# A change to a kernel

A Trainium2 kernel in Tile for eight cores. Each change is traced through the code before it is run; then its result is given, and at the end why.

## The inputs

From the reference program:

~~~python
D_MODEL = 1024
BATCH = 1
SEQ = 1024
DEPTH = 2
CHUNK = 64
LEFT_CHUNKS = 8
BAND = LEFT_CHUNKS + 1
ATTN_HEAD_DIM = 64
ATTN_HEADS = D_MODEL // ATTN_HEAD_DIM
MAX_REL = 256
DN_HEAD_DIM = 128
DN_HEADS = D_MODEL // DN_HEAD_DIM
DN_WIDTH = DN_HEADS * DN_HEAD_DIM
CONV_K = 4
D_FF = 4 * D_MODEL
EPS = 1e-6
N_MIXERS = 2
N_ATTN_LAYERS = (DEPTH + 1) // 2
N_DN_LAYERS = DEPTH // 2
kernel_name = "hybrid_chunk_attn_gated_deltanet_encoder"
_drawn_inputs = setup_float32
def setup_float32(seed: int = 0) -> dict:
    key = jax.random.key(0)
    ks = jax.random.split(key, 18)
    f32 = jnp.float32
    def nrm(k, shape, fan_in, gain=1.0):
        return jax.random.normal(k, shape, f32) * (gain * fan_in ** -0.5)
    def gains(k, shape):
        return 1.0 + 0.02 * jax.random.normal(k, shape, f32)
    NA, NB = N_ATTN_LAYERS, N_DN_LAYERS
    x = jax.random.normal(ks[0], (BATCH, SEQ, D_MODEL), f32)
    attn_norm = gains(ks[1], (NA, D_MODEL))
    attn_w_qkv = nrm(ks[2], (NA, D_MODEL, 3 * D_MODEL), D_MODEL)
    attn_rel_bias = 0.1 * jax.random.normal(ks[3], (NA, ATTN_HEADS, 2 * MAX_REL + 1), f32)
    attn_w_o = nrm(ks[4], (NA, D_MODEL, D_MODEL), D_MODEL)
    dn_norm = gains(ks[5], (NB, D_MODEL))
    dn_w_in = nrm(ks[6], (NB, D_MODEL, 4 * DN_WIDTH + 2 * DN_HEADS), D_MODEL)
    dn_conv_w = nrm(ks[7], (NB, CONV_K, 3 * DN_WIDTH), CONV_K)
    dn_a_log = jnp.log(jax.random.uniform(ks[8], (NB, DN_HEADS), f32, 1.0, 16.0))
    dt = jnp.exp(jax.random.uniform(ks[9], (NB, DN_HEADS), f32,
                                    math.log(1e-3), math.log(1e-1)))
    dn_dt_bias = dt + jnp.log(-jnp.expm1(-dt))
    dn_head_norm = gains(ks[10], (NB, DN_HEAD_DIM))
    dn_w_o = nrm(ks[11], (NB, DN_WIDTH, D_MODEL), DN_WIDTH)
    mlp_norm = gains(ks[12], (DEPTH, D_MODEL))
    mlp_w_up = nrm(ks[13], (DEPTH, D_MODEL, D_FF), D_MODEL)
    mlp_w_down = nrm(ks[14], (DEPTH, D_FF, D_MODEL), D_FF, gain=0.5)
    final_norm = gains(ks[15], (D_MODEL,))
    return {"x": x, "attn_norm": attn_norm, "attn_w_qkv": attn_w_qkv,
            "attn_rel_bias": attn_rel_bias, "attn_w_o": attn_w_o,
            "dn_norm": dn_norm, "dn_w_in": dn_w_in, "dn_conv_w": dn_conv_w,
            "dn_a_log": dn_a_log, "dn_dt_bias": dn_dt_bias, "dn_head_norm": dn_head_norm,
            "dn_w_o": dn_w_o, "mlp_norm": mlp_norm, "mlp_w_up": mlp_w_up,
            "mlp_w_down": mlp_w_down, "final_norm": final_norm}
def setup_float32(seed=0):
    import zlib
    import numpy as np
    out = dict(_drawn_inputs(seed))
    spreads = {}
    factors = {'attn_norm': 8.0,
     'attn_rel_bias': 5.131,
     'dn_norm': 3.475,
     'dn_head_norm': 16.223,
     'mlp_norm': 3.303,
     'final_norm': 8.173}
    for name, (base, spread) in spreads.items():
        noise = np.random.default_rng([zlib.crc32(name.encode()), seed]).standard_normal(out[name].shape)
        drawn = base * np.exp(spread * noise) if base else spread * noise
        out[name] = __import__('jax').numpy.asarray(drawn.astype(out[name].dtype))
    for name, factor in factors.items():
        out[name] = (out[name] * factor).astype(out[name].dtype)
    return out
def setup_inputs():
    return {k: jnp.asarray(v).astype(jnp.bfloat16) for k, v in setup_float32(0).items()}
~~~

## The kernel

This version passes the check below. Parts that the changes do not touch are left out, as marked.

~~~python
import concourse.bass as bass
import concourse.tile as tile
from concourse import mybir
_N = 8
_AX = ("core_a", "core_b", "hbm")
BF = mybir.dt.bfloat16
F16 = mybir.dt.float16
F32 = mybir.dt.float32
AF = mybir.ActivationFunctionType
ALU = mybir.AluOpType
X = mybir.AxisListType.X
NEG = -1.0e30
EPS = 1e-6
def input_shard_spec():
    return {
        "attn_rel_bias": (None, _AX, None),
        "dn_a_log": (None, _AX),
        "dn_dt_bias": (None, _AX),
    }
def kernel(tc, ins, outs):
    nc = tc.nc
    out = outs[0]
    pid = nc.sync.partition_id()
    P = 128
    GROUPS = [list(range(_N))]
# ... lines 26 to 28 left out
    RING = 8
    cpool = tc.alloc_tile_pool(name="const", bufs=1)
    wpool = tc.alloc_tile_pool(name="wring", bufs=RING)
    def ctile(shape, dt, name, bufs=1, tag=None):
        return cpool.tile(shape, dt, name=name, tag=tag or name, bufs=bufs)
    nc.scalar.preload_act_table_set("natural_log_exp_and_others")
    last_dma = [None]
    def wload(kind, layer, c):
        t = wpool.tile([P, 4096], BF, name="wchunk", tag="wchunk")
# ... lines 38 to 55 left out
    identB = ctile([P, P], BF, "identB")
# ... lines 57 to 67 left out
    ap_ = tc.alloc_tile_pool(name="attn", bufs=1)
    def atile(shape, dt, name, bufs=1):
        return ap_.tile(shape, dt, name=name, tag=name, bufs=bufs)
    pa = tc.alloc_tile_pool(name="psA", bufs=1, space=bass.MemoryType.PSUM)
    def pstile(shape, dt, tag, bufs):
        return pa.tile(shape, dt, name=tag, tag=tag, bufs=bufs)
    def warm(ps, rhs, n):
        for _ in range(n):
            nc.tensor.matmul(ps, lhsT=warmB[:, 0:P], rhs=rhs, start=True, stop=True)
# ... lines 77 to 80 left out
    def load_x(t):
        nc.sync.dma_start(out=x_sb[t][:], in_=x_in[t * P:(t + 1) * P, :])
    def load_wq(w):
        nc.sync.dma_start(out=wq_raw[:, w, :, :],
                          in_=wqkv_in[:, bass.ds(pid * P + w * 1024, P)].rearrange("(b p) n -> p b n", p=P))
# ... lines 86 to 91 left out
    def load_bias():
        for h in range(2):
            src = relsb[0:1, h, 129:130]
            src = bass.AP(tensor=src.tensor, offset=src.offset, ap=[list(src.ap[0]), [1, P], [1, 640]])
            nc.sync.dma_start(out=Fb[:, h, :], in_=src)
        nc.gpsimd.memset(Fb[0:64, :, 0:64], NEG)
        nc.gpsimd.memset(Fb[64:128, :, 576:640], NEG)
# ... lines 99 to 119 left out
    wdn = ctile([P, 8, 514], F16, "wdn")
    ab2 = ctile([P, 2], BF, "ab2")
# ... lines 122 to 140 left out
    V = atile([P, 8, P], F16, "V")
# ... lines 142 to 144 left out
    o_all = ctile([P, 1024], BF, "o_all")
    ssq = atile([P, 8], F32, "ssq")
    rs8 = atile([P, 8], F32, "rs8")
    def transpose_tile(t):
        junk = atile([P, 1024], BF, "junk", 2)
        nc.scalar.activation(out=junk[:], in_=x_sb[t][:], func=AF.Square, accum_out=ssq[:, t:t + 1])
        tp = pstile([P, 8, P], BF, "m", 4)
        for b in range(8):
            nc.tensor.transpose(tp[:, b, :], x_sb[t][:, b * P:(b + 1) * P], identB[:])
        nc.vector.tensor_copy(hT[t // 4][:, :, (t % 4) * P:(t % 4 + 1) * P], tp[:])
    def vec_prep():
        vps = pstile([P, 1024], BF, "m", 4)
        nc.tensor.transpose(vps[:, 0:8], rowsA[:], identB[0:8, 0:8])
        nc.vector.tensor_copy(vecA[:], vps[:, 0:8])
        for w in (1, 0, 2):
            (nc.gpsimd if w == 2 else nc.vector).tensor_tensor(
                out=wq[:, w, :, :], in0=wq_raw[:, w, :, :], in1=vecA[:].unsqueeze(2).to_broadcast([P, 8, P]),
                op=ALU.mult)
    def vec_rest():
        vps = pstile([P, 1024], BF, "m", 4)
        nc.tensor.transpose(vps[:, 0:37], rows[0:37, :], identB[0:37, 0:37])
        nc.vector.tensor_copy(vecs[:, 0:37], vps[:, 0:37])
    def stats(i):
        sl = slice(4 * i, 4 * i + 4)
        nc.scalar.activation(out=rs8[:, sl], in_=ssq[:, sl], func=AF.Ln, scale=1.0 / 1024, bias=epsc[:])
        nc.scalar.activation(out=rs8[:, sl], in_=rs8[:, sl], func=AF.Exp, scale=-0.5)
        D = atile([P, 4, P], F32, "D", 2)
        (nc.gpsimd if i else nc.vector).tensor_tensor(out=D[:], in0=identF[:].unsqueeze(1).to_broadcast([P, 4, P]),
                                in1=rs8[:, sl].unsqueeze(2).to_broadcast([P, 4, P]), op=ALU.mult)
        ps = pstile([P, 512], F32, "m", 4)
        nc.tensor.matmul(ps[:], lhsT=onesF[:], rhs=D[:].rearrange("p a b -> p (a b)"), start=True, stop=True)
        rb = atile([P, 512], F32, "rb", 2)
        nc.scalar.copy(rb[:], ps[:])
        return rb
# ... lines 179 to 194 left out
        for hf in range(2):
# ... lines 196 to 205 left out
    def scores(t, h):
        kb0 = max(0, t - 4)
        n = t - kb0 + 1
        S = pstile([P, 1024], F32, "s", 2)
# ... lines 210 to 224 left out
    def flip(t, h, Pm):
        n = t - max(0, t - 4) + 1
        tp = pstile([P, 8, P], F16, "m", 4)
        for i in range(n):
            nc.tensor.transpose(tp[:, i, :], Pm[:, i * P:(i + 1) * P], identH[:])
        PT = atile([P, 5, P], F16, "PT", 3)
        nc.vector.tensor_copy(PT[:, 0:n, :], tp[:, 0:n, :])
        return PT
    ops, o_tok = {}, {}
    def values(t, h, PT, rr):
        kb0 = max(0, t - 4)
        n = t - kb0 + 1
        if h == 0:
            ops[t] = pstile([P, P], F32, "m", 4)
            o_tok[t] = atile([P, P], BF, "o_tok", 2)
        sl = slice(h * 64, h * 64 + 64)
        for i in range(n):
            nc.tensor.matmul(ops[t][:, sl], lhsT=PT[:, i, :], rhs=V[:, kb0 + i, sl], start=(i == 0), stop=(i == n - 1))
        nc.scalar.mul(o_tok[t][:, sl], ops[t][:, sl], rr[:])
    def collect(t):
        tp = pstile([P, P], BF, "m", 4)
        nc.tensor.transpose(tp[:], o_tok[t][:], identB[:])
        nc.vector.tensor_copy(o_all[:, t * P:(t + 1) * P], tp[:])
# ... lines 248 to 293 left out
    def a2a(dst, src):
        with tc.collective(replica_groups=GROUPS, shared_outs=[dst], sems=1) as cc:
            (recv,) = cc.sems
            cc.remote_dma_broadcast_einops(dst, src, remote_sem=recv, rearrange="R p (S t) -> S p R t")
            return cc.wait_inc(recv, 16, acquire=[dst])
    oT = ctile([P, 8, P], BF, "oT")
    a2a(oT[:], o_all[:])
    pb = tc.alloc_tile_pool(name="psB", bufs=8, space=bass.MemoryType.PSUM, reuse_waits="tile")
    def bank(shape=None, dt=F32):
        return pb.tile(shape or [P, 512], dt, name="bk", tag="bk", bufs=8)
    wps = bank()
    warm(wps[:], o_all[:, 512:1024], 8)
    def out_proj(wt, oT_, resT, vm, nm_):
        xnT = ctile([P, 8, P], F32, nm_ + "T")
        xwT = ctile([P, 8, P], BF, nm_ + "w")
        sq = ctile([P, 8, P], BF, nm_ + "sq")
        for g in range(2):
            sl = slice(g * 4, g * 4 + 4)
            ps = bank([P, 4, P])
            for cb in range(4):
                c = g * 4 + cb
                for f in range(8):
                    nc.tensor.matmul(ps[:, cb, :], lhsT=wt[f // 4][:, f % 4, c * P:(c + 1) * P], rhs=oT_[:, f, :],
                                     start=(f == 0), stop=(f == 7))
            nc.vector.tensor_tensor(out=xnT[:, sl, :], in0=ps[:], in1=resT[:, sl, :], op=ALU.add)
            nc.vector.tensor_tensor(out=xwT[:, sl, :], in0=xnT[:, sl, :],
                                    in1=vm[:, sl].unsqueeze(2).to_broadcast([P, 4, P]), op=ALU.mult)
            nc.scalar.square(sq[:, sl, :], xnT[:, sl, :])
        return xnT, xwT, sq
    def mlp_up(layer, xwT, r2=None):
        aT = ctile([P, 32, P], BF, "aT")
        for c in range(8):
            if c >= len(up_t[layer]):
                up_t[layer].append(wload("up", layer, c))
            wt = up_t[layer][c]
            ps = bank([P, 4, P])
            for f in range(4):
                for b in range(8):
                    nc.tensor.matmul(ps[:, f, :], lhsT=wt[:, b, f * P:(f + 1) * P], rhs=xwT[:, b, :],
                                     start=(b == 0), stop=(b == 7))
            r = ctile([P, 4, P], BF, "relu", 3)
            nc.scalar.activation(out=r[:], in_=ps[:], func=AF.Relu)
            r_ = r
            if r2 is not None:
                r_ = ctile([P, 4, P], BF, "relu2", 2)
                nc.gpsimd.tensor_tensor(out=r_[:], in0=r[:], in1=r2[:].unsqueeze(1).to_broadcast([P, 4, P]),
                                        op=ALU.mult)
            nc.vector.tensor_tensor(out=aT[:, c * 4:(c + 1) * 4, :], in0=r[:], in1=r_[:], op=ALU.mult)
        return aT
    x1T, x1w, sq1 = out_proj(wo_t, oT, xT, v_m0, "x1")
    ssp = bank([P, P])
    for b in range(8):
        nc.tensor.matmul(ssp[:], lhsT=onesB[:], rhs=sq1[:, b, :], start=(b == 0), stop=(b == 7))
    r2 = ctile([P, P], F32, "r2")
    nc.vector.tensor_scalar(out=r2[:], in0=ssp[:], scalar1=1.0 / 1024, scalar2=EPS, op0=ALU.mult, op1=ALU.add)
    nc.vector.reciprocal(r2[:], r2[:])
    aT = mlp_up(0, x1w, r2)
    yb = [bank([P, 4, P]) for _ in range(2)]
    dts_ = [wload("down", 0, c) for c in range(8)]
    order = [(c, f, cb) for c in range(6) for f in range(4) for cb in range(8)]
    order += [(c, f, qd * 2 + cb) for qd in range(4) for c in (6, 7) for f in range(4) for cb in range(2)]
    x2T = ctile([P, 8, P], F32, "x2T")
    sq2 = ctile([P, 8, P], BF, "x1sq")
    ssp = bank([P, P])
    def x2_quarter(qd):
        sl = slice(qd * 2, qd * 2 + 2)
        nc.vector.tensor_tensor(out=x2T[:, sl, :], in0=yb[qd // 2][:, (qd % 2) * 2:(qd % 2) * 2 + 2, :],
                                in1=x1T[:, sl, :], op=ALU.add)
        nc.scalar.square(sq2[:, sl, :], x2T[:, sl, :])
    def x2_stat(qd):
        for b in range(2 * qd, 2 * qd + 2):
            nc.tensor.matmul(ssp[:], lhsT=onesB[:], rhs=sq2[:, b, :], start=(b == 0), stop=(b == 7))
    for n_, (c, f, cb) in enumerate(order):
        ff = c * 4 + f
        nc.tensor.matmul(yb[cb // 4][:, cb % 4, :], lhsT=dts_[c][:, f, cb * P:(cb + 1) * P], rhs=aT[:, ff, :],
                         start=(ff == 0 and cb % 4 == 0), stop=(ff == 31), skip_group_check=True)
        if n_ >= 192 and n_ % 16 == 15:
            x2_quarter((n_ - 192) // 16)
            if n_ >= 224:
                x2_stat((n_ - 224) // 16)
    x2_stat(2)
    x2_stat(3)
    rd = ctile([P, P], F32, "rd")
    nc.scalar.activation(out=rd[:], in_=ssp[:], func=AF.Ln, scale=1.0 / 1024, bias=epsc[:])
    nc.scalar.activation(out=rd[:], in_=rd[:], func=AF.Exp, scale=-0.5)
    hown = [ctile([P, 4, P], BF, "hown%d" % g) for g in range(2)]
    for g in range(2):
        sl = slice(g * 4, g * 4 + 4)
        nc.vector.tensor_tensor(out=hown[g][:], in0=x2T[:, sl, :],
                                in1=rd[:].unsqueeze(1).to_broadcast([P, 4, P]), op=ALU.mult)
    dp = tc.alloc_tile_pool(name="dn", bufs=1, reuse_waits="tile")
    def dtile(shape, dt, name, bufs=1):
        return dp.tile(shape, dt, name=name, tag=name, bufs=bufs)
# ... lines 387 to 390 left out
    jgt = dtile([P, P], BF, "jgt")
    nc.gpsimd.tensor_tensor(out=jgt[:], in0=jge[:], in1=identB[:], op=ALU.subtract)
    utF = dtile([P, P], F32, "utF")
    nc.gpsimd.tensor_copy(utF[:], jge[:])
# ... lines 395 to 400 left out
    nc.gpsimd.memset(blk[:, 7, :], 1.0)
    nc.gpsimd.tensor_copy(blk[:, 0, :], identB[:])
    for l in range(1, 7):
        b = 1 << l
# ... lines 405 to 414 left out
    half = dtile([P, 8], F32, "half")
# ... lines 416 to 419 left out
    for w in range(3):
        p_ = dtile([P, 1027], BF, "pr%d" % w)
        nc.gpsimd.memset(p_[:, 0:3], 0.0)
        pr.append(p_)
    hg = [dtile([P, 8, 4, P], BF, "hg%d" % g) for g in range(2)]
    with tc.collective(replica_groups=GROUPS, shared_outs=[t[:] for t in hg], sems=2) as cc:
        for g in range(2):
            cc.remote_dma_broadcast_einops(hg[g][:], hown[g][:], remote_sem=cc.sems[g], repeat="R p b t -> S p R b t")
        for g in range(2):
            agw = cc.wait_inc(cc.sems[g], 16, acquire=[hg[g][:]])
    wps = bank()
    warm(wps[:], hown[0][:].rearrange("p a b -> p (a b)"), 24)
    def wload_late(*a):
        t = wload(*a)
        tc.add_manual_dep(last_dma[0].ins, agw.ins.name,
                          mybir.DependencyInfo(mybir.DependencyClass.Sync, mybir.DependencyReason.DATA),
                          reason="gather first")
        return t
    wo2 = [wload_late("wo2", 0, c) for c in range(2)]
    up_t[1] = [wload_late("up", 1, c) for c in range(RING - 2)]
    zs = ctile([P, 8, P], BF, "zs", tag="x1w")
    ab = dtile([P, 8, 2], F32, "ab")
    def zab(q):
        zps = bank([P, 2, 130])
        for k in range(2):
            for b in range(8):
                nc.tensor.matmul(zps[:, k, :], lhsT=hg[b // 4][:, 2 * q + k, b % 4, :], rhs=wdn[:, b, 384:514],
                                 start=(b == 0), stop=(b == 7))
        nc.vector.tensor_copy(ab[:, 2 * q:2 * q + 2, :], zps[:, :, 128:130])
        nc.scalar.copy(zs[:, 2 * q:2 * q + 2, :], zps[:, :, 0:128])
    for q in range(4):
        zab(q)
    abf = dtile([P, 2], F32, "abf")
    nc.vector.tensor_copy(abf[:], ab2[:])
    nega = dtile([P, 1], F32, "nega")
    nc.scalar.activation(out=nega[:], in_=abf[:, 0:1], func=AF.Exp)
    nc.vector.tensor_scalar(out=nega[:], in0=nega[:], scalar1=-1.0, scalar2=None, op0=ALU.mult)
    av = dtile([P, 8], F32, "av")
    nc.vector.tensor_scalar(out=av[:], in0=ab[:, :, 0], scalar1=abf[:, 1:2], scalar2=None, op0=ALU.add)
    aneg = dtile([P, 8], F32, "aneg")
    nc.vector.scalar_tensor_tensor(out=aneg[:], in0=av[:], scalar=-1.0, in1=av[:], op0=ALU.mult, op1=ALU.min)
    nc.scalar.activation(out=aneg[:], in_=aneg[:], func=AF.Exp)
    nc.scalar.activation(out=aneg[:], in_=aneg[:], func=AF.Ln, bias=1.0)
    nc.vector.scalar_tensor_tensor(out=av[:], in0=av[:], scalar=0.0, in1=aneg[:], op0=ALU.max, op1=ALU.add)
    g = dtile([P, 8], F32, "g")
    nc.vector.tensor_scalar(out=g[:], in0=av[:], scalar1=nega[:], scalar2=None, op0=ALU.mult)
    beta = dtile([P, 8], F32, "beta")
    nc.scalar.activation(out=beta[:], in_=ab[:, :, 1], func=AF.Exp, scale=-1.0)
    nc.vector.tensor_scalar(out=beta[:], in0=beta[:], scalar1=1.0, scalar2=None, op0=ALU.add)
    nc.vector.reciprocal(beta[:], beta[:])
    gcc = dtile([P, 8], F32, "gcc")
    dti = dtile([P, 8, P], BF, "dti")
    egr = dtile([P, 8, P], BF, "egr")
    gl = dtile([P, 8], F32, "gl")
    egc = dtile([P, 8], F32, "egc")
    kdc = dtile([P, 8], F32, "kdc")
    egl = dtile([P, 8], F32, "egl")
    def decay():
        gps = bank([P, 512])
        nc.tensor.matmul(gps[:, 0:8], lhsT=utF[:], rhs=g[:], start=True, stop=True)
        nc.vector.tensor_copy(gcc[:], gps[:, 0:8])
        yield
        for hf in range(2):
            sl = slice(hf * 4, hf * 4 + 4)
            ps = bank([P, 4, P])
            for k in range(4):
                c = hf * 4 + k
                nc.tensor.matmul(ps[:, k, :], lhsT=g[:, c:c + 1].to_broadcast([P, P]), rhs=utF[:], start=True, stop=True)
            nc.vector.tensor_copy(gl[:, sl], ps[:, :, P - 1])
            nc.scalar.activation(out=egr[:, sl, :], in_=ps[:], func=AF.Exp)
            dif = ctile([P, 4, P], F32, "dif", tag="xT")
            for k in range(4):
                c = hf * 4 + k
                nc.vector.scalar_tensor_tensor(out=dif[:, k, :], in0=ps[:, k, :], scalar=gcc[:, c:c + 1], in1=mcap[:],
                                               op0=ALU.subtract, op1=ALU.min)
            nc.scalar.activation(out=dti[:, sl, :], in_=dif[:], func=AF.Exp)
            yield
        nc.scalar.activation(out=egc[:], in_=gcc[:], func=AF.Exp)
        nc.vector.tensor_tensor(out=kdc[:], in0=gl[:], in1=gcc[:], op=ALU.subtract)
        nc.scalar.activation(out=kdc[:], in_=kdc[:], func=AF.Exp)
        nc.scalar.activation(out=egl[:], in_=gl[:], func=AF.Exp)
        yield
    G = 4
    T = 256
    o_dn = ctile([P, 1024], BF, "o_dn", tag="o_all")
    St = [None]
    W2 = [P, 2, P]
    def zgate(q):
        sl = slice(2 * q, 2 * q + 2)
        zt = dtile(W2, BF, "zt", 2)
        nc.scalar.activation(out=zt[:], in_=zs[:, sl, :], func=AF.Tanh, scale=0.5)
        nc.vector.scalar_tensor_tensor(out=zs[:, sl, :], in0=zt[:], scalar=1.0, in1=zs[:, sl, :], op0=ALU.add,
                                       op1=ALU.mult)
    def group(gi):
        ch = slice(2 * gi, 2 * gi + 2)
        s2 = [None] * 3
        sqr = [None] * 3
        for w in (1, 0, 2):
            ps = bank(W2)
            for b in range(8):
                nc.tensor.matmul(ps[:], lhsT=wdn[:, b, w * P:(w + 1) * P], rhs=hg[b // 4][:, ch, b % 4, :], start=(b == 0), stop=(b == 7))
            nc.scalar.copy(pr[w][:, 3 + gi * T:3 + (gi + 1) * T].rearrange("p (a t) -> p a t", a=2), ps[:])
            yield
        for w in (1, 0, 2):
            ps = bank([P, T])
            for j in range(4):
                nc.tensor.matmul(ps[:], lhsT=cdiag[:, w, j, :], rhs=pr[w][:, gi * T + j:gi * T + j + T],
                                 start=(j == 0), stop=(j == 3))
            th = dtile([P, T], BF, "th", 4)
            nc.scalar.activation(out=th[:], in_=ps[:], func=AF.Tanh, scale=0.5)
            s2[w] = dtile([P, T], BF, "s2_%d" % w, 4)
            nc.vector.scalar_tensor_tensor(out=s2[w][:], in0=th[:], scalar=1.0, in1=ps[:], op0=ALU.add, op1=ALU.mult)
            if w < 2:
                sqr[w] = dtile([P, T], BF, "sqr%d" % w, 3)
                nc.scalar.square(sqr[w][:], s2[w][:])
            yield
        qs, ks, vs = s2
        skp = bank([P, 4])
        for w in (1, 0):
            for k in range(2):
                nc.tensor.matmul(skp[:, w * 2 + k:w * 2 + k + 1], lhsT=sqr[w][:, k * P:(k + 1) * P],
                                 rhs=onesB[:, 0:1], start=True, stop=True)
        skh = dtile([P, 4], F32, "skh", 2)
        nc.vector.tensor_scalar(out=skh[:], in0=skp[:], scalar1=4 * EPS, scalar2=None, op0=ALU.add)
        r2c = dtile([P, 4], F32, "r2c", 2)
        nc.vector.reciprocal(r2c[:], skh[:])
        sc = dtile([P, 2], F32, "sc", 4)
        nc.vector.tensor_tensor(out=sc[:], in0=beta[:, ch], in1=r2c[:, 2:4], op=ALU.mult)
        nsc = dtile([P, 2], F32, "nsc", 4)
        nc.vector.tensor_scalar(out=nsc[:], in0=sc[:], scalar1=-1.0, scalar2=None, op0=ALU.mult)
        srt = dtile([P, 4], F32, "srt", 4)
        nc.gpsimd.tensor_tensor(out=srt[:], in0=skh[:], in1=half[:, 0:4], op=ALU.pow)
        vsc = dtile([P, 2], F32, "vsc", 4)
        nc.vector.tensor_scalar(out=vsc[:], in0=srt[:, 2:4], scalar1=0.5, scalar2=None, op0=ALU.mult)
        fq = dtile([P, 2], F32, "fq", 4)
        nc.vector.scalar_tensor_tensor(out=fq[:], in0=srt[:, 0:2], scalar=DNS, in1=r2c[:, 0:2], op0=ALU.mult,
                                       op1=ALU.mult)
        ps = bank([P, 2, 2, P])
        for k in range(2):
            ksl = slice(k * P, (k + 1) * P)
            nc.tensor.matmul(ps[:, 0, k, :], lhsT=ks[:, ksl], rhs=ks[:, ksl], start=True, stop=True)
            nc.tensor.matmul(ps[:, 1, k, :], lhsT=ks[:, ksl], rhs=qs[:, ksl], start=True, stop=True)
        NT = dtile(W2, BF, "NT", 4)
        for k in range(2):
            nc.vector.scalar_tensor_tensor(out=NT[:, k, :], in0=ps[:, 0, k, :], scalar=sc[:, k:k + 1],
                                           in1=dti[:, 2 * gi + k, :], op0=ALU.mult, op1=ALU.mult)
        mt = dtile(W2, BF, "mt", 4)
        nc.vector.tensor_tensor(out=mt[:], in0=NT[:], in1=lm[:, 0, :].unsqueeze(1).to_broadcast(W2), op=ALU.mult)
        Y = dtile(W2, BF, "Y", 4)
        nc.vector.tensor_tensor(out=Y[:], in0=identB[:].unsqueeze(1).to_broadcast(W2), in1=mt[:], op=ALU.subtract)
        cts = []
        for l in range(1, 7):
            ct = dtile(W2, BF, "ct", 18)
            nc.gpsimd.tensor_tensor(out=ct[:], in0=NT[:], in1=lm[:, l, :].unsqueeze(1).to_broadcast(W2), op=ALU.mult)
            cts.append(ct)
        qkT = dtile(W2, BF, "qkT", 4)
        nc.vector.tensor_tensor(out=qkT[:], in0=ps[:, 1, :, :], in1=dti[:, ch, :], op=ALU.mult)
        yield
        ps = bank(W2, BF)
        for k in range(2):
            nc.tensor.transpose(ps[:, k, :], Y[:, k, :], identB[:])
        Xm = dtile(W2, BF, "X", 4)
        nc.vector.tensor_copy(Xm[:], ps[:])
        ps = bank([P, 4, P], BF)
        for k in range(2):
            nc.tensor.transpose(ps[:, k, :], vs[:, k * P:(k + 1) * P], identB[:])
            nc.tensor.transpose(ps[:, 2 + k, :], ks[:, k * P:(k + 1) * P], identB[:])
        rhs = dtile([P, 2, 2 * P], BF, "rhs", 4)
        kd = dtile(W2, BF, "kd", 4)
        for k in range(2):
            c = 2 * gi + k
            nc.scalar.mul(rhs[:, k, 0:P], ps[:, k, :], vsc[:, k:k + 1])
            nc.scalar.mul(rhs[:, k, P:2 * P], ps[:, 2 + k, :], egc[:, c:c + 1])
            nc.scalar.mul(kd[:, k, :], ps[:, 2 + k, :], kdc[:, c:c + 1])
        qeg = dtile(W2, BF, "qeg", 4)
        nc.gpsimd.tensor_tensor(out=qeg[:], in0=qs[:].rearrange("p (c t) -> p c t", c=2), in1=egr[:, ch, :],
                                op=ALU.mult)
        eglI = dtile(W2, BF, "eglI", 4)
        nc.gpsimd.tensor_tensor(out=eglI[:], in0=identB[:].unsqueeze(1).to_broadcast(W2),
                                in1=egl[:, ch].unsqueeze(2).to_broadcast(W2), op=ALU.mult)
        yield
        zgate(gi)
        yield
        for l in range(1, 7):
            b = 1 << l
            ct = cts[l - 1]
            ps = bank(W2)
            for k in range(2):
                nc.tensor.matmul(ps[:, k, :], lhsT=ct[:, k, :], rhs=Xm[:, k, :], start=True, stop=True)
            T1 = dtile(W2, BF, "T1", 6)
            nc.scalar.copy(T1[:], ps[:])
            yield
            ps = bank([P, 2, 2, 64])
            Xv = Xm[:].rearrange("p c (n two b) -> p (c n) two b", two=2, b=b)
            Yv = Y[:].rearrange("p c (n two b) -> p (c n) two b", two=2, b=b)
# ... lines 615 to 624 left out
                                        in1=ps[:, 0, :, :].rearrange("p c (n b) -> p (c n) b", b=b), op=ALU.subtract)
            nc.vector.tensor_tensor(out=Yv[:, :, 1, :], in0=Yv[:, :, 1, :],
                                    in1=ps[:, 1, :, :].rearrange("p c (n b) -> p (c n) b", b=b), op=ALU.subtract)
            yield
        ps = bank([P, 2, 2 * P])
        for k in range(2):
            nc.tensor.matmul(ps[:, k, :], lhsT=Y[:, k, :], rhs=rhs[:, k, :], start=True, stop=True)
        uw = dtile([P, 2, 2 * P], BF, "uw", 4)
        for k in range(2):
            nc.scalar.mul(uw[:, k, P:2 * P], ps[:, k, P:2 * P], nsc[:, k:k + 1])
            nc.vector.tensor_scalar(out=uw[:, k, 0:P], in0=ps[:, k, 0:P], scalar1=sc[:, k:k + 1], scalar2=None,
                                    op0=ALU.mult)
        yield
        ps = bank([P, 2, 2, P])
        for k in range(2):
            nc.tensor.matmul(ps[:, 0, k, :], lhsT=identB[:], rhs=eglI[:, k, :], start=True, stop=False)
            nc.tensor.matmul(ps[:, 0, k, :], lhsT=uw[:, k, P:2 * P], rhs=kd[:, k, :], start=False, stop=True)
        for k in range(2):
            nc.tensor.matmul(ps[:, 1, k, :], lhsT=identB[:], rhs=qeg[:, k, :], start=True, stop=False)
            nc.tensor.matmul(ps[:, 1, k, :], lhsT=uw[:, k, P:2 * P], rhs=qkT[:, k, :], start=False, stop=True)
        AQ = dtile([P, 2, 2, P], BF, "AQ", 4)
        nc.vector.tensor_copy(AQ[:, 0], ps[:, 0])
        nc.scalar.copy(AQ[:, 1], ps[:, 1])
        yield
        ob = bank(W2)
        for k in range(2):
            c = 2 * gi + k
            S0 = St[-1]
            if c < 7:
                ps = bank([P, P])
                nc.tensor.matmul(ps[:], lhsT=kd[:, k, :], rhs=uw[:, k, 0:P], start=True, stop=(c == 0))
                if c > 0:
                    nc.tensor.matmul(ps[:], lhsT=AQ[:, 0, k, :], rhs=S0[:], start=False, stop=True)
                S = dtile([P, P], BF, "St", 4)
                nc.vector.tensor_copy(S[:], ps[:])
                St.append(S)
            nc.tensor.matmul(ob[:, k, :], lhsT=qkT[:, k, :], rhs=uw[:, k, 0:P], start=True, stop=(c == 0))
            if c > 0:
                nc.tensor.matmul(ob[:, k, :], lhsT=AQ[:, 1, k, :], rhs=S0[:], start=False, stop=True)
        so = dtile([P, 2], F32, "so", 2)
        for k in range(2):
            jk = dtile([P, P], BF, "jk", 2)
            nc.scalar.activation(out=jk[:], in_=ob[:, k, :], func=AF.Square, accum_out=so[:, k:k + 1])
        yield
        nc.vector.tensor_tensor(out=so[:], in0=so[:], in1=fq[:], op=ALU.mult)
        nc.vector.tensor_tensor(out=so[:], in0=so[:], in1=fq[:], op=ALU.mult)
        nc.vector.tensor_scalar(out=so[:], in0=so[:], scalar1=1.0 / 128, scalar2=EPS, op0=ALU.mult, op1=ALU.add)
        nc.gpsimd.tensor_tensor(out=so[:], in0=so[:], in1=mhalf[:, 0:2], op=ALU.pow)
        fo = dtile([P, 2], F32, "fo", 2)
        nc.vector.scalar_tensor_tensor(out=fo[:], in0=so[:], scalar=0.5, in1=fq[:], op0=ALU.mult, op1=ALU.mult)
        yield
        ps = bank(W2, BF)
        for k in range(2):
            og = dtile([P, P], BF, "og", 3)
            nc.vector.scalar_tensor_tensor(out=og[:], in0=ob[:, k, :], scalar=fo[:, k:k + 1],
                                           in1=zs[:, 2 * gi + k, :], op0=ALU.mult, op1=ALU.mult)
            nc.tensor.transpose(ps[:, k, :], og[:], identB[:])
        nc.scalar.mul(o_dn[:, gi * T:(gi + 1) * T].rearrange("p (c t) -> p c t", c=2), ps[:], v_hn)
    live = [decay()]
    step = 0
    while step == 0 or live or step < SKEW * G:
        if step % SKEW == 0 and step // SKEW < G:
            live.insert(0, group(step // SKEW))
        live = [it for it in live if next(it, 0) is None]
        step += 1
    oT2 = ctile([P, 8, P], BF, "oT")
    a2a(oT2[:], o_dn[:])
    wps = bank()
    warm(wps[:], o_dn[:, 512:1024], 8)
    nc.scalar.preload_act_table_set("natural_log_exp_and_others")
    dp.release()
    x3T, x3w, sq3 = out_proj(wo2, oT2, x2T, v_m1, "x1")
    ssp = bank([P, 1])
    for b in range(8):
        nc.tensor.matmul(ssp[:], lhsT=sq3[:, b, :], rhs=onesB[:, 0:1], start=(b == 0), stop=(b == 7))
    rc = ctile([P, 1], F32, "rc")
    nc.vector.tensor_scalar(out=rc[:], in0=ssp[:], scalar1=1.0 / 1024, scalar2=EPS, op0=ALU.mult, op1=ALU.add)
    nc.vector.reciprocal(rc[:], rc[:])
    x3 = ctile([P, 1024], F32, "x3", tag="xT")
    for g_ in range(2):
        ps = bank([P, 512])
        for cb in range(4):
            nc.tensor.transpose(ps[:, cb * P:(cb + 1) * P], x3T[:, g_ * 4 + cb, :], identF[:])
        nc.vector.tensor_copy(x3[:, g_ * 512:(g_ + 1) * 512], ps[:])
    aT = mlp_up(1, x3w)
    yb = [bank([P, 512]) for _ in range(2)]
    for c in range(8):
        wt = wload("down", 1, c)
# ... lines 713 to 718 left out
    for g_ in range(2):
        sl = slice(g_ * 512, (g_ + 1) * 512)
        nc.vector.scalar_tensor_tensor(out=x3[:, sl], in0=yb[g_][:], scalar=rc[:], in1=x3[:, sl], op0=ALU.mult,
                                       op1=ALU.add)
        jk = ctile([P, 512], BF, "relu", 3)
        nc.scalar.activation(out=jk[:], in_=x3[:, sl], func=AF.Square, accum_out=s4[:, g_:g_ + 1])
    r4 = ctile([P, 1], F32, "r4")
    nc.vector.tensor_tensor(out=r4[:], in0=s4[:, 0:1], in1=s4[:, 1:2], op=ALU.add)
    nc.scalar.activation(out=r4[:], in_=r4[:], func=AF.Ln, scale=1.0 / 1024, bias=epsc[:])
    nc.scalar.activation(out=r4[:], in_=r4[:], func=AF.Exp, scale=-0.5)
    yo = ctile([P, 1024], BF, "yo", tag="x_own")
    fp = tc.alloc_tile_pool(name="fin", bufs=1)
    every = [fp.tile([P, 8, 512], BF, name="every%d" % i) for i in range(2)]
    for g_ in range(2):
        sl = slice(g_ * 512, (g_ + 1) * 512)
        nc.vector.scalar_tensor_tensor(out=yo[:, sl], in0=x3[:, sl], scalar=r4[:], in1=wf[:, sl], op0=ALU.mult,
                                       op1=ALU.mult)
    with tc.collective(replica_groups=GROUPS, shared_outs=[e[:] for e in every], sems=2) as cc:
        for g_ in range(2):
            cc.remote_dma_broadcast_einops(every[g_][:], yo[:, g_ * 512:(g_ + 1) * 512], remote_sem=cc.sems[g_],
# ... lines 739 to 745 left out
    wpool.release()
    cpool.release()
DNS = 128.0 ** -0.5
SKEW = 6
~~~

## The check

Each version is built for the chip and then run in the instruction-level simulator with its race detector on. The run must end, and the outputs must be finite and agree with the reference within bounds. A version can fail by a data race, a semaphore race, a deadlock, NaN or inf, wrong values, a read of memory that it has not written, or a refusal by the build. The simulator fills memory that was never written with NaN and refuses most reads of bytes that still belong to an earlier tile. Tile gives a tile its slot at its first write; tiles of one tag take their slots in the order in which the code first writes them, while other ready work may be reordered; a deadlock over slots is found when the kernel is built.

## Change 1, to the kernel above

~~~diff
--- before.py
+++ after.py
@@ -439,34 +439,12 @@
     up_t[1] = [wload_late("up", 1, c) for c in range(RING - 2)]
     zs = ctile([P, 8, P], BF, "zs", tag="x1w")
     ab = dtile([P, 8, 2], F32, "ab")
-    def zab(q):
-        zps = bank([P, 2, 130])
-        for k in range(2):
-            for b in range(8):
-                nc.tensor.matmul(zps[:, k, :], lhsT=hg[b // 4][:, 2 * q + k, b % 4, :], rhs=wdn[:, b, 384:514],
-                                 start=(b == 0), stop=(b == 7))
-        nc.vector.tensor_copy(ab[:, 2 * q:2 * q + 2, :], zps[:, :, 128:130])
-        nc.scalar.copy(zs[:, 2 * q:2 * q + 2, :], zps[:, :, 0:128])
-    for q in range(4):
-        zab(q)
     abf = dtile([P, 2], F32, "abf")
-    nc.vector.tensor_copy(abf[:], ab2[:])
     nega = dtile([P, 1], F32, "nega")
-    nc.scalar.activation(out=nega[:], in_=abf[:, 0:1], func=AF.Exp)
-    nc.vector.tensor_scalar(out=nega[:], in0=nega[:], scalar1=-1.0, scalar2=None, op0=ALU.mult)
     av = dtile([P, 8], F32, "av")
-    nc.vector.tensor_scalar(out=av[:], in0=ab[:, :, 0], scalar1=abf[:, 1:2], scalar2=None, op0=ALU.add)
     aneg = dtile([P, 8], F32, "aneg")
-    nc.vector.scalar_tensor_tensor(out=aneg[:], in0=av[:], scalar=-1.0, in1=av[:], op0=ALU.mult, op1=ALU.min)
-    nc.scalar.activation(out=aneg[:], in_=aneg[:], func=AF.Exp)
-    nc.scalar.activation(out=aneg[:], in_=aneg[:], func=AF.Ln, bias=1.0)
-    nc.vector.scalar_tensor_tensor(out=av[:], in0=av[:], scalar=0.0, in1=aneg[:], op0=ALU.max, op1=ALU.add)
     g = dtile([P, 8], F32, "g")
-    nc.vector.tensor_scalar(out=g[:], in0=av[:], scalar1=nega[:], scalar2=None, op0=ALU.mult)
     beta = dtile([P, 8], F32, "beta")
-    nc.scalar.activation(out=beta[:], in_=ab[:, :, 1], func=AF.Exp, scale=-1.0)
-    nc.vector.tensor_scalar(out=beta[:], in0=beta[:], scalar1=1.0, scalar2=None, op0=ALU.add)
-    nc.vector.reciprocal(beta[:], beta[:])
     gcc = dtile([P, 8], F32, "gcc")
     dti = dtile([P, 8, P], BF, "dti")
     egr = dtile([P, 8, P], BF, "egr")
@@ -474,53 +452,80 @@
     egc = dtile([P, 8], F32, "egc")
     kdc = dtile([P, 8], F32, "kdc")
     egl = dtile([P, 8], F32, "egl")
+    nc.vector.tensor_copy(abf[:], ab2[:])
+    nc.scalar.activation(out=nega[:], in_=abf[:, 0:1], func=AF.Exp)
+    nc.vector.tensor_scalar(out=nega[:], in0=nega[:], scalar1=-1.0, scalar2=None, op0=ALU.mult)
+    G = 4
+    T = 256
+    o_dn = ctile([P, 1024], BF, "o_dn", tag="o_all")
+    St = [None]
+    W2 = [P, 2, P]
     def decay():
+        aps = bank([P, 8, 2])
+        for R in range(8):
+            for b in range(8):
+                nc.tensor.matmul(aps[:, R, :], lhsT=hg[b // 4][:, R, b % 4, :], rhs=wdn[:, b, 512:514],
+                                 start=(b == 0), stop=(b == 7))
+        nc.vector.tensor_copy(ab[:], aps[:])
+        yield 1.2
+        nc.vector.tensor_scalar(out=av[:], in0=ab[:, :, 0], scalar1=abf[:, 1:2], scalar2=None, op0=ALU.add)
+        nc.vector.scalar_tensor_tensor(out=aneg[:], in0=av[:], scalar=-1.0, in1=av[:], op0=ALU.mult, op1=ALU.min)
+        nc.scalar.activation(out=aneg[:], in_=aneg[:], func=AF.Exp)
+        nc.scalar.activation(out=aneg[:], in_=aneg[:], func=AF.Ln, bias=1.0)
+        nc.scalar.activation(out=beta[:], in_=ab[:, :, 1], func=AF.Exp, scale=-1.0)
+        nc.vector.scalar_tensor_tensor(out=av[:], in0=av[:], scalar=0.0, in1=aneg[:], op0=ALU.max, op1=ALU.add)
+        nc.vector.tensor_scalar(out=g[:], in0=av[:], scalar1=nega[:], scalar2=None, op0=ALU.mult)
+        nc.vector.tensor_scalar(out=beta[:], in0=beta[:], scalar1=1.0, scalar2=None, op0=ALU.add)
+        nc.vector.reciprocal(beta[:], beta[:])
+        yield 1.8
         gps = bank([P, 512])
         nc.tensor.matmul(gps[:, 0:8], lhsT=utF[:], rhs=g[:], start=True, stop=True)
         nc.vector.tensor_copy(gcc[:], gps[:, 0:8])
-        yield
+        nc.scalar.activation(out=egc[:], in_=gcc[:], func=AF.Exp)
+        yield 0.5
         for hf in range(2):
             sl = slice(hf * 4, hf * 4 + 4)
             ps = bank([P, 4, P])
             for k in range(4):
                 c = hf * 4 + k
                 nc.tensor.matmul(ps[:, k, :], lhsT=g[:, c:c + 1].to_broadcast([P, P]), rhs=utF[:], start=True, stop=True)
-            nc.vector.tensor_copy(gl[:, sl], ps[:, :, P - 1])
-            nc.scalar.activation(out=egr[:, sl, :], in_=ps[:], func=AF.Exp)
             dif = ctile([P, 4, P], F32, "dif", tag="xT")
             for k in range(4):
                 c = hf * 4 + k
                 nc.vector.scalar_tensor_tensor(out=dif[:, k, :], in0=ps[:, k, :], scalar=gcc[:, c:c + 1], in1=mcap[:],
                                                op0=ALU.subtract, op1=ALU.min)
+            nc.vector.tensor_copy(gl[:, sl], ps[:, :, P - 1])
+            nc.scalar.activation(out=egr[:, sl, :], in_=ps[:], func=AF.Exp)
+            yield 0.9
             nc.scalar.activation(out=dti[:, sl, :], in_=dif[:], func=AF.Exp)
-            yield
-        nc.scalar.activation(out=egc[:], in_=gcc[:], func=AF.Exp)
+            yield 0.6 if hf == 0 else 0.2
         nc.vector.tensor_tensor(out=kdc[:], in0=gl[:], in1=gcc[:], op=ALU.subtract)
         nc.scalar.activation(out=kdc[:], in_=kdc[:], func=AF.Exp)
         nc.scalar.activation(out=egl[:], in_=gl[:], func=AF.Exp)
-        yield
-    G = 4
-    T = 256
-    o_dn = ctile([P, 1024], BF, "o_dn", tag="o_all")
-    St = [None]
-    W2 = [P, 2, P]
     def zgate(q):
         sl = slice(2 * q, 2 * q + 2)
+        zps = bank(W2)
+        for k in range(2):
+            for b in range(8):
+                nc.tensor.matmul(zps[:, k, :], lhsT=hg[b // 4][:, 2 * q + k, b % 4, :], rhs=wdn[:, b, 384:512],
+                                 start=(b == 0), stop=(b == 7))
+            if k == 0:
+                yield 0.6
+        yield 0.6
         zt = dtile(W2, BF, "zt", 2)
-        nc.scalar.activation(out=zt[:], in_=zs[:, sl, :], func=AF.Tanh, scale=0.5)
-        nc.vector.scalar_tensor_tensor(out=zs[:, sl, :], in0=zt[:], scalar=1.0, in1=zs[:, sl, :], op0=ALU.add,
-                                       op1=ALU.mult)
+        nc.scalar.activation(out=zt[:], in_=zps[:], func=AF.Tanh, scale=0.5)
+        nc.vector.scalar_tensor_tensor(out=zs[:, sl, :], in0=zt[:], scalar=1.0, in1=zps[:], op0=ALU.add, op1=ALU.mult)
     def group(gi):
         ch = slice(2 * gi, 2 * gi + 2)
         s2 = [None] * 3
         sqr = [None] * 3
-        for w in (1, 0, 2):
+        def proj(w):
             ps = bank(W2)
             for b in range(8):
-                nc.tensor.matmul(ps[:], lhsT=wdn[:, b, w * P:(w + 1) * P], rhs=hg[b // 4][:, ch, b % 4, :], start=(b == 0), stop=(b == 7))
+                nc.tensor.matmul(ps[:], lhsT=wdn[:, b, w * P:(w + 1) * P], rhs=hg[b // 4][:, ch, b % 4, :],
+                                 start=(b == 0), stop=(b == 7))
             nc.scalar.copy(pr[w][:, 3 + gi * T:3 + (gi + 1) * T].rearrange("p (a t) -> p a t", a=2), ps[:])
-            yield
-        for w in (1, 0, 2):
+        def conv(w):
             ps = bank([P, T])
             for j in range(4):
                 nc.tensor.matmul(ps[:], lhsT=cdiag[:, w, j, :], rhs=pr[w][:, gi * T + j:gi * T + j + T],
@@ -532,7 +537,18 @@
             if w < 2:
                 sqr[w] = dtile([P, T], BF, "sqr%d" % w, 3)
                 nc.scalar.square(sqr[w][:], s2[w][:])
-            yield
+        proj(1)
+        yield PT
+        proj(0)
+        yield PT
+        conv(1)
+        yield PT * 0.5
+        proj(2)
+        yield PT
+        conv(0)
+        yield PT * 0.5
+        conv(2)
+        yield 0.7
         qs, ks, vs = s2
         skp = bank([P, 4])
         for w in (1, 0):
@@ -541,29 +557,24 @@
                                  rhs=onesB[:, 0:1], start=True, stop=True)
         skh = dtile([P, 4], F32, "skh", 2)
         nc.vector.tensor_scalar(out=skh[:], in0=skp[:], scalar1=4 * EPS, scalar2=None, op0=ALU.add)
+        srt = dtile([P, 4], F32, "srt", 4)
+        nc.gpsimd.tensor_tensor(out=srt[:], in0=skh[:], in1=half[:, 0:4], op=ALU.pow)
+        ps = bank([P, 2, 2, P])
+        for k in range(2):
+            ksl = slice(k * P, (k + 1) * P)
+            nc.tensor.matmul(ps[:, 0, k, :], lhsT=ks[:, ksl], rhs=ks[:, ksl], start=True, stop=True)
+            nc.tensor.matmul(ps[:, 1, k, :], lhsT=ks[:, ksl], rhs=qs[:, ksl], start=True, stop=True)
         r2c = dtile([P, 4], F32, "r2c", 2)
         nc.vector.reciprocal(r2c[:], skh[:])
         sc = dtile([P, 2], F32, "sc", 4)
         nc.vector.tensor_tensor(out=sc[:], in0=beta[:, ch], in1=r2c[:, 2:4], op=ALU.mult)
-        nsc = dtile([P, 2], F32, "nsc", 4)
-        nc.vector.tensor_scalar(out=nsc[:], in0=sc[:], scalar1=-1.0, scalar2=None, op0=ALU.mult)
-        srt = dtile([P, 4], F32, "srt", 4)
-        nc.gpsimd.tensor_tensor(out=srt[:], in0=skh[:], in1=half[:, 0:4], op=ALU.pow)
-        vsc = dtile([P, 2], F32, "vsc", 4)
-        nc.vector.tensor_scalar(out=vsc[:], in0=srt[:, 2:4], scalar1=0.5, scalar2=None, op0=ALU.mult)
-        fq = dtile([P, 2], F32, "fq", 4)
-        nc.vector.scalar_tensor_tensor(out=fq[:], in0=srt[:, 0:2], scalar=DNS, in1=r2c[:, 0:2], op0=ALU.mult,
-                                       op1=ALU.mult)
-        ps = bank([P, 2, 2, P])
-        for k in range(2):
-            ksl = slice(k * P, (k + 1) * P)
-            nc.tensor.matmul(ps[:, 0, k, :], lhsT=ks[:, ksl], rhs=ks[:, ksl], start=True, stop=True)
-            nc.tensor.matmul(ps[:, 1, k, :], lhsT=ks[:, ksl], rhs=qs[:, ksl], start=True, stop=True)
         NT = dtile(W2, BF, "NT", 4)
         for k in range(2):
             nc.vector.scalar_tensor_tensor(out=NT[:, k, :], in0=ps[:, 0, k, :], scalar=sc[:, k:k + 1],
                                            in1=dti[:, 2 * gi + k, :], op0=ALU.mult, op1=ALU.mult)
-        mt = dtile(W2, BF, "mt", 4)
+        qkT = dtile(W2, BF, "qkT", 4)
+        nc.vector.tensor_tensor(out=qkT[:], in0=ps[:, 1, :, :], in1=dti[:, ch, :], op=ALU.mult)
+        mt = dtile(W2, BF, "mt", 2)
         nc.vector.tensor_tensor(out=mt[:], in0=NT[:], in1=lm[:, 0, :].unsqueeze(1).to_broadcast(W2), op=ALU.mult)
         Y = dtile(W2, BF, "Y", 4)
         nc.vector.tensor_tensor(out=Y[:], in0=identB[:].unsqueeze(1).to_broadcast(W2), in1=mt[:], op=ALU.subtract)
@@ -572,34 +583,23 @@
             ct = dtile(W2, BF, "ct", 18)
             nc.gpsimd.tensor_tensor(out=ct[:], in0=NT[:], in1=lm[:, l, :].unsqueeze(1).to_broadcast(W2), op=ALU.mult)
             cts.append(ct)
-        qkT = dtile(W2, BF, "qkT", 4)
-        nc.vector.tensor_tensor(out=qkT[:], in0=ps[:, 1, :, :], in1=dti[:, ch, :], op=ALU.mult)
-        yield
+        yield 2.4
         ps = bank(W2, BF)
         for k in range(2):
             nc.tensor.transpose(ps[:, k, :], Y[:, k, :], identB[:])
         Xm = dtile(W2, BF, "X", 4)
         nc.vector.tensor_copy(Xm[:], ps[:])
-        ps = bank([P, 4, P], BF)
-        for k in range(2):
-            nc.tensor.transpose(ps[:, k, :], vs[:, k * P:(k + 1) * P], identB[:])
-            nc.tensor.transpose(ps[:, 2 + k, :], ks[:, k * P:(k + 1) * P], identB[:])
+        nsc = dtile([P, 2], F32, "nsc", 4)
+        nc.vector.tensor_scalar(out=nsc[:], in0=sc[:], scalar1=-1.0, scalar2=None, op0=ALU.mult)
+        vsc = dtile([P, 2], F32, "vsc", 4)
+        nc.vector.tensor_scalar(out=vsc[:], in0=srt[:, 2:4], scalar1=0.5, scalar2=None, op0=ALU.mult)
+        fq = dtile([P, 2], F32, "fq", 4)
+        nc.vector.scalar_tensor_tensor(out=fq[:], in0=srt[:, 0:2], scalar=DNS, in1=r2c[:, 0:2], op0=ALU.mult,
+                                       op1=ALU.mult)
+        yield 0.7
         rhs = dtile([P, 2, 2 * P], BF, "rhs", 4)
         kd = dtile(W2, BF, "kd", 4)
-        for k in range(2):
-            c = 2 * gi + k
-            nc.scalar.mul(rhs[:, k, 0:P], ps[:, k, :], vsc[:, k:k + 1])
-            nc.scalar.mul(rhs[:, k, P:2 * P], ps[:, 2 + k, :], egc[:, c:c + 1])
-            nc.scalar.mul(kd[:, k, :], ps[:, 2 + k, :], kdc[:, c:c + 1])
-        qeg = dtile(W2, BF, "qeg", 4)
-        nc.gpsimd.tensor_tensor(out=qeg[:], in0=qs[:].rearrange("p (c t) -> p c t", c=2), in1=egr[:, ch, :],
-                                op=ALU.mult)
-        eglI = dtile(W2, BF, "eglI", 4)
-        nc.gpsimd.tensor_tensor(out=eglI[:], in0=identB[:].unsqueeze(1).to_broadcast(W2),
-                                in1=egl[:, ch].unsqueeze(2).to_broadcast(W2), op=ALU.mult)
-        yield
-        zgate(gi)
-        yield
+        tk = [None]
         for l in range(1, 7):
             b = 1 << l
             ct = cts[l - 1]
@@ -608,7 +608,25 @@
                 nc.tensor.matmul(ps[:, k, :], lhsT=ct[:, k, :], rhs=Xm[:, k, :], start=True, stop=True)
             T1 = dtile(W2, BF, "T1", 6)
             nc.scalar.copy(T1[:], ps[:])
-            yield
+            if l == 1:
+                tk[0] = bank([P, 4, P], BF)
+                for k in range(2):
+                    nc.tensor.transpose(tk[0][:, k, :], vs[:, k * P:(k + 1) * P], identB[:])
+                    nc.tensor.transpose(tk[0][:, 2 + k, :], ks[:, k * P:(k + 1) * P], identB[:])
+            if l in (1, 2):
+                k = l - 1
+                c = 2 * gi + k
+                nc.scalar.mul(rhs[:, k, 0:P], tk[0][:, k, :], vsc[:, k:k + 1])
+                nc.scalar.mul(rhs[:, k, P:2 * P], tk[0][:, 2 + k, :], egc[:, c:c + 1])
+                nc.scalar.mul(kd[:, k, :], tk[0][:, 2 + k, :], kdc[:, c:c + 1])
+            if l == 2:
+                qeg = dtile(W2, BF, "qeg", 4)
+                nc.gpsimd.tensor_tensor(out=qeg[:], in0=qs[:].rearrange("p (c t) -> p c t", c=2), in1=egr[:, ch, :],
+                                        op=ALU.mult)
+                eglI = dtile(W2, BF, "eglI", 4)
+                nc.gpsimd.tensor_tensor(out=eglI[:], in0=identB[:].unsqueeze(1).to_broadcast(W2),
+                                        in1=egl[:, ch].unsqueeze(2).to_broadcast(W2), op=ALU.mult)
+            yield 0.75
             ps = bank([P, 2, 2, 64])
             Xv = Xm[:].rearrange("p c (n two b) -> p (c n) two b", two=2, b=b)
             Yv = Y[:].rearrange("p c (n two b) -> p (c n) two b", two=2, b=b)
@@ -625,7 +643,7 @@
                                         in1=ps[:, 0, :, :].rearrange("p c (n b) -> p (c n) b", b=b), op=ALU.subtract)
             nc.vector.tensor_tensor(out=Yv[:, :, 1, :], in0=Yv[:, :, 1, :],
                                     in1=ps[:, 1, :, :].rearrange("p c (n b) -> p (c n) b", b=b), op=ALU.subtract)
-            yield
+            yield 0.85
         ps = bank([P, 2, 2 * P])
         for k in range(2):
             nc.tensor.matmul(ps[:, k, :], lhsT=Y[:, k, :], rhs=rhs[:, k, :], start=True, stop=True)
@@ -634,7 +652,7 @@
             nc.scalar.mul(uw[:, k, P:2 * P], ps[:, k, P:2 * P], nsc[:, k:k + 1])
             nc.vector.tensor_scalar(out=uw[:, k, 0:P], in0=ps[:, k, 0:P], scalar1=sc[:, k:k + 1], scalar2=None,
                                     op0=ALU.mult)
-        yield
+        yield 1.1
         ps = bank([P, 2, 2, P])
         for k in range(2):
             nc.tensor.matmul(ps[:, 0, k, :], lhsT=identB[:], rhs=eglI[:, k, :], start=True, stop=False)
@@ -645,7 +663,7 @@
         AQ = dtile([P, 2, 2, P], BF, "AQ", 4)
         nc.vector.tensor_copy(AQ[:, 0], ps[:, 0])
         nc.scalar.copy(AQ[:, 1], ps[:, 1])
-        yield
+        yield 1.2
         ob = bank(W2)
         for k in range(2):
             c = 2 * gi + k
@@ -661,18 +679,21 @@
             nc.tensor.matmul(ob[:, k, :], lhsT=qkT[:, k, :], rhs=uw[:, k, 0:P], start=True, stop=(c == 0))
             if c > 0:
                 nc.tensor.matmul(ob[:, k, :], lhsT=AQ[:, 1, k, :], rhs=S0[:], start=False, stop=True)
+            if k == 0:
+                yield 0.6
+        yield 0.4
         so = dtile([P, 2], F32, "so", 2)
         for k in range(2):
             jk = dtile([P, P], BF, "jk", 2)
             nc.scalar.activation(out=jk[:], in_=ob[:, k, :], func=AF.Square, accum_out=so[:, k:k + 1])
-        yield
+        yield 0.6
         nc.vector.tensor_tensor(out=so[:], in0=so[:], in1=fq[:], op=ALU.mult)
         nc.vector.tensor_tensor(out=so[:], in0=so[:], in1=fq[:], op=ALU.mult)
         nc.vector.tensor_scalar(out=so[:], in0=so[:], scalar1=1.0 / 128, scalar2=EPS, op0=ALU.mult, op1=ALU.add)
         nc.gpsimd.tensor_tensor(out=so[:], in0=so[:], in1=mhalf[:, 0:2], op=ALU.pow)
+        yield 2.0
         fo = dtile([P, 2], F32, "fo", 2)
         nc.vector.scalar_tensor_tensor(out=fo[:], in0=so[:], scalar=0.5, in1=fq[:], op0=ALU.mult, op1=ALU.mult)
-        yield
         ps = bank(W2, BF)
         for k in range(2):
             og = dtile([P, P], BF, "og", 3)
@@ -680,13 +701,18 @@
                                            in1=zs[:, 2 * gi + k, :], op0=ALU.mult, op1=ALU.mult)
             nc.tensor.transpose(ps[:, k, :], og[:], identB[:])
         nc.scalar.mul(o_dn[:, gi * T:(gi + 1) * T].rearrange("p (c t) -> p c t", c=2), ps[:], v_hn)
-    live = [decay()]
-    step = 0
-    while step == 0 or live or step < SKEW * G:
-        if step % SKEW == 0 and step // SKEW < G:
-            live.insert(0, group(step // SKEW))
-        live = [it for it in live if next(it, 0) is None]
-        step += 1
+    PT = 1.15
+    queue = [(0.0, 0, decay())]
+    queue += [(1.0 + 6.1 * i, 1 + i, group(i)) for i in range(G)]
+    queue += [(24.5 + 3.0 * i, 5 + i, zgate(i)) for i in range(G)]
+    ENG = mybir.EngineType
+    with tc.manual_schedule(engines={ENG.PE, ENG.Activation, ENG.DVE, ENG.Pool}):
+        while queue:
+            queue.sort(key=lambda e: e[:2])
+            t_, n_, gen_ = queue.pop(0)
+            dt_ = next(gen_, None)
+            if dt_ is not None:
+                queue.append((t_ + dt_, n_, gen_))
     oT2 = ctile([P, 8, P], BF, "oT")
     a2a(oT2[:], o_dn[:])
     wps = bank()
@@ -746,4 +772,3 @@
     wpool.release()
     cpool.release()
 DNS = 128.0 ** -0.5
-SKEW = 6
~~~

### Trace

1. Hunks in order.
 - `zab` and its four calls go. With them go the only printed writes of `zs` before the groups, and the writes of `ab`.
 - The small gate arithmetic (`av`, `aneg`, `g`, `beta`) moves into `decay`, which gains one PSUM bank, `aps` [P,8,2]. `nega` stays outside.
 - `G`, `T`, `o_dn`, `St` and `W2` move up. In `decay`, `dif` (tag `xT`) is now made before `gl`/`egr`, and every yield gains a number.
 - `zgate` becomes a generator with its own bank `zps`. It is the writer of `zs`.
 - `group`: projections and convolutions are reordered. `srt`, `qkT`, `nsc`, `vsc` and `fq` move, `mt` goes from 4 to 2 buffers, and the token transposes become `tk`, used at l=1 and l=2. The call of `zgate(gi)` is gone.
 - The driver becomes a queue sorted by time under `tc.manual_schedule` for four engines. `SKEW` goes.

2. Driver semantics. `queue.sort(key=lambda e: e[:2])`, `pop(0)`, `next(gen_, None)`, then re-append at `t_ + dt_`. The Python order of the instructions is therefore fixed by these numbers alone, and no data condition delays a piece. Tile derives dependencies from that traced order, so a read traced before its write gets no read-after-write edge. Every cross-generator value needs its writer's time to be the smaller one.

3. Times of `decay`:
 - 0.0: `aps`, `ab`
 - 1.2: `beta`, `g`
 - 3.0: `gcc`, `egc`
 - 3.5: first half, `gl`, `egr`
 - 4.4: `dti[0:4]`
 - 5.0: second half
 - 5.9: `dti[4:8]`
 - 6.1: `kdc`, `egl`, end

4. Times of `group(0)`, started at 1.0:
 - 1.0 proj(1), 2.15 proj(0), 3.3 conv(1), 3.875 proj(2), 5.025 conv(0), 5.6 conv(2)
 - 6.3: `skp` to `ct`
 - 8.7: `Xm`, `nsc`, `vsc`, `fq`
 - 9.4: l=1, first half; each l adds 0.75+0.85=1.6, so l=2 is at 11.0, l=6 at 17.4, and the loop leaves at 19.0
 - 19.0 `uw`, 20.1 `AQ`, 21.3 `ob` k=0, 21.9 `ob` k=1, 22.3 squares, 22.9 pow, 24.9 output

 Group i is later by 6.1·i.

5. Does `group(0)` meet `decay`'s values after their writes? `beta[:, ch]` and `dti[:, ch, :]` are read at 6.3 and written at 1.2 and 4.4. `egc` and `kdc` are read at 9.4 and 11.0, written at 3.0 and 6.1. `egr` and `egl` are read at 11.0, written at 3.5 and 6.1. `group(1)` reads `dti[2:4]` at 12.4. All are in order. `nega` and `abf` are written before the queue.

6. Inside a group: conv(1) at 3.3 follows proj(1) at 1.0, conv(0) follows proj(0), and conv(2) at 5.6 follows proj(2) at 3.875. The columns read by conv end at `gi*T + 3 + T - 1`, the last one that proj wrote. For gi=0 the first three columns come from the memset; for gi=1 they are group 0's columns, written by 3.875, before 10.4. `s2` is complete before `qs, ks, vs = s2`. `nsc` (8.7) precedes `uw` (19.0), and `eglI`/`qeg` (11.0) precede 20.1. `PT = 1.15` is bound before any generator is resumed, and `flip` has its own local `PT`.

7. State chain. `S0 = St[-1]` for group 1 is taken at 21.3+6.1=27.4, after group 0 appended its second state at 21.9. Groups 2 and 3 follow at 33.5 and 39.6. The new yield between k=0 and k=1 lets no other group append, because group 1's turn comes 6.1 later. This closes by the numbers.

8. Slots. `mt` is read only in its own piece, so 2 buffers serve. `r2c` lives from 6.3 to 8.7, and the next group's starts at 12.4. `ct` lives from 6.3 to 17.4, at most two groups, which is 12 of 18. `so` lives 2.6 units and `St` has 4 buffers. For PSUM, banks held across yields are `ob` (21.3 to 24.9), `tk` (9.4 to 11.0) and `zps` (1.2 units). Other banks are consumed in their piece, the pieces of `decay` holding none beyond `dif`'s source. `dif` in `xT`: the first is read at 4.4 and the second is first written at 5.0. No hold-up is visible against 8 banks.

9. Operand legality. `aps` takes columns 512:514 and `zps` takes 384:512 of the 514-wide `wdn`. `zt` is made by ScalarE from PSUM. The VectorE product has `in0=zt` in SBUF and one PSUM input, `in1=zps`, within the one-PSUM-input limit that the Trainium skill states for VectorE. GpSimd's moved operations (`srt`, `qeg`, `eglI`) read only SBUF. The `aps` and `zps` accumulation runs are closed one after another within their bank, so no two groups of sums are open at once.

10. Now `zs`, whose writer moved. The write is `nc.vector.scalar_tensor_tensor(out=zs[:, sl, :], in0=zt[:], ..., in1=zps[:], ...)` after two yields of 0.6. For `zgate(0)`: 24.5 gives the matmuls of k=0, 25.1 those of k=1, 25.7 `zt` and the write of `zs[:, 0:2, :]`. The read is `in1=zs[:, 2 * gi + k, :]` in the last piece of `group`. For `group(0)` that piece runs at 24.9, from step 4. Does the read come before the write?

11. Rechecking the sum for `group(0)`: 1.0+1.15+1.15+0.575+1.15+0.575+0.7 = 6.3; +2.4+0.7 = 9.4; +9.6 = 19.0; +1.1+1.2 = 21.3; +0.6+0.4+0.6+2.0 = 24.9. At that point `zgate(0)` has run only its 24.5 piece and stands queued at 25.1. So 24.9 is popped first, and `og` for k=0 and k=1 reads `zs[:, 0:2, :]` 0.8 units before the write.

12. Is there another writer of those bytes? `zs = ctile([P, 8, P], BF, "zs", tag="x1w")` only names a tile in the slot that held `x1w`. `zab`'s `nc.scalar.copy(zs...)` is deleted. No other `zgate` has started, since `zgate(1)` begins at 27.5. The tile has had no first write, so by Tile's rule it has no slot yet, and its bytes are unwritten or `x1w`'s. The left-out lines inside the l loop are surrounded by X/Y updates and name no printed `zs` write.

13. The other trips: group 1 outputs at 31.0 against `zgate(1)` at 28.7; group 2 at 37.1 against 31.7; group 3 at 43.2 against 34.7. These are ordered. Only group 0 reads early, and it does so on every schedule, because the order is fixed in Python.

14. Weighing. The early read of `zs` by `group(0)` is certain. It should be met as a read of a tile never written, either when the tile without a slot is read or when the simulator refuses the bytes. NaN or wrong values would be the later form. Slot deadlock and PSUM conflict found no support. The forecast is a failure by reading unwritten memory.

Verdict before the run: it reads memory that it has not written, or goes out of bounds (chance of passing: 4 in 100).

### Result

The version read memory that it had not written, or went out of bounds.

~~~text
concourse.bass_interp.WorkerFailure: Worker process crashed during simulation: 1 (exit code 1), 2 (exit code 1), 3 (exit code 1), 4 (exit code 1), 5 (exit code 1), 6 (exit code 1), 7 (exit code 1), 8 (exit code 1)
Worker 1 raised RuntimeError: Attempt to read data for sbuf tensor zs_1717 (id: 230) accessed memory that's potentially conflicting with
- x1w_912 (line 33, id: 174)
(The other workers' errors are in this exception's `raised`, and on stderr.)
~~~

## Trying a fix

Steps 10 and 11 found this: `zs_1717`, sharing tag `x1w` with `x1w_912`, is read at 24.9 before its write at 25.7. The first `zgate` must finish earlier. Its start constant is the one line that sets this, and it keeps the generator and the manual order.

~~~diff
--- before.py
+++ after.py
@@ -705,5 +705,5 @@
     queue = [(0.0, 0, decay())]
     queue += [(1.0 + 6.1 * i, 1 + i, group(i)) for i in range(G)]
-    queue += [(24.5 + 3.0 * i, 5 + i, zgate(i)) for i in range(G)]
+    queue += [(22.5 + 3.0 * i, 5 + i, zgate(i)) for i in range(G)]
     ENG = mybir.EngineType
     with tc.manual_schedule(engines={ENG.PE, ENG.Activation, ENG.DVE, ENG.Pool}):
~~~

The writes of `zs` now come at 23.7, 26.7, 29.7 and 32.7, before the reads at 24.9, 31.0, 37.1 and 43.2. The first `zps` now overlaps `ob` of group 0 and `tk` of group 2, so three banks of eight are held across yields. `zt` stays within its piece. What remains is a fault behind the first one, such as in the left-out lines or the manual schedule; the printed order shows none. Chance of passing: 90 in 100.

The patched version passed the check.

The run confirms that moving the `zgate` starts to 22.5 closes the early read and uncovers no second fault; the patched version was not run on a chip. This cures the fault and keeps every part of the change. It adds the order that was missing, of group 0's `og` products after their gate. The three later gates move too and had no need to. The start is not "the one line that sets this": the yields of `zgate` and `group`, and the start of `group(0)`, set it as well.

## Why change 1 failed

The order in which pieces are traced is fixed by the numbers in `queue`, and Tile can order a read after a write only if the write was traced first. So each gate's last piece has to come before the `og` product of its group. Before the change, `zab` filled `zs` ahead of all groups, and each group called `zgate(gi)` before its output.

A chip would be harmed too (not run): in the failing order the gate of the first two chunks is multiplied from bytes that were not yet computed, giving wrong output.

The trace in hindsight. The forecast before the change was run was right, by the right cause; steps 10 to 12 decided it.

One number is false. Step 6 says group 0's columns are written "by 3.875, before 10.4"; the first convolution of group 1 is conv(1) at 3.3 + 6.1 = 9.4, and 10.4 matches no piece. The order still holds. Step 1 says that every yield of `decay` gains a number, but its last bare `yield` is removed. Step 8 also makes a needless exception of `dif`'s source: that bank is read out before `yield 0.9`, and only `dif` itself, in SBUF, is carried over the yield.

Step 12 leans on the left-out lines inside the l loop having no `zs` write; the result agrees. The message also settles which of its two alternatives applied: the bytes conflicted with `x1w`. The doubts about slots, PSUM and the state chain are settled, the one about slots by the build and the others in simulation, for the order of the patched version, which differs only in the start times of `zgate`.

To carry over. When generators are interleaved by hand-set times and a producer becomes its own generator, add the yields up to its actual write and compare that with the consumer's read for every index, the first included; a start time earlier than the read is not enough.
